# A change to a kernel

A Trainium2 kernel in raw Bass. Each change is traced through the code before it is run; then its result is given, and at the end why.

## The inputs

From the reference program:

~~~python
D_MODEL = 1024
BATCH = 1
SEQ = 256
DEPTH = 2
RNN_WIDTH = 1024
RNN_BLOCKS = 16
RNN_CONV = 4
LRU_C = 8.0
NSA_HEADS = 16
NSA_KV_HEADS = 4
HEAD_DIM = 64
GQA_REP = NSA_HEADS // NSA_KV_HEADS
CMP_BLOCK = 32
CMP_STRIDE = 16
CMP_HIDDEN = 128
SLC_BLOCK = 64
SLC_TOPK = 4
WINDOW = 256
Q_CHUNK = 64
FORCE_BONUS = 1.0e4
ROPE_THETA = 500000.0
ROPE_DIM = HEAD_DIM // 4
SC_WIDTH = D_MODEL
SC_CONV = 3
D_FF = 2816
FFN_CONV = 3
EPS = 1e-6
NEG = -1e30
AB_SPLITS = (RNN_WIDTH, RNN_WIDTH, NSA_HEADS * HEAD_DIM) + (NSA_KV_HEADS * HEAD_DIM,) * 6 + (3 * NSA_HEADS,)
AB_IN = sum(AB_SPLITS)
AB_MIX = RNN_WIDTH + NSA_HEADS * HEAD_DIM
GRID_W = 64
CTX_LEN = 256
MIX_W = D_MODEL
POOL_W = MIX_W // 2
POOL_GROUPS = 4
POOL_WINDOWS = (2, 4, 8, 16)
POOL_GC = POOL_W // POOL_GROUPS
MLA_HEADS = 8
QK_NOPE = 64
QK_ROPE = 32
V_HEAD = 64
Q_LORA = D_MODEL // 4
KV_LORA = D_MODEL // 4
IN_W = POOL_W + Q_LORA + KV_LORA + QK_ROPE
ROPE_AXIS = QK_ROPE // 2
ROPE_BASE = 10000.0
Q_BLOCK = 128
def setup_inputs(seed=0):
    out = dict(first_inputs(seed))
    for name, value in second_inputs(seed + 1).items():
        if name != "x":
            out[name + "_2"] = value
    return out
def setup_inputs(seed=0):
    import zlib
    import numpy as np
    out = dict(_drawn_inputs(seed))
    spreads = {}
    factors = {'norm_ffn_post': 3.023,
     'lru_b_r': 8.0,
     'lru_b_i': 6.581,
     'cmp_pe_k': 8.0,
     'cmp_pe_v': 7.321,
     'sc_conv_b': 5.784,
     'ffn_conv_b': 3.211,
     'ctx_2': 8.0,
     'c_ctx_2': 8.0,
     'ada_b_2': 3.625,
     'pool_scale_2': 50.67,
     'q_norm_2': 8.0,
     'q_up_2': 8.0,
     'kv_norm_2': 8.0,
     'kv_up_2': 5.479,
     'hy_conv_b_2': 8.0,
     'hy_fb1_2': 6.082,
     'hy_fb2_2': 5.454,
     'hy_fb3_2': 3.773,
     'hy_freq_2': 8.0}
    for name, (base, spread) in spreads.items():
        noise = np.random.default_rng([zlib.crc32(name.encode()), seed]).standard_normal(out[name].shape)
        drawn = base * np.exp(spread * noise) if base else spread * noise
        out[name] = __import__('jax').numpy.asarray(drawn.astype(out[name].dtype))
    for name, factor in factors.items():
        out[name] = (out[name] * factor).astype(out[name].dtype)
    return out
~~~

## The kernel

This version passes the check below. Parts that the changes do not touch are left out, as marked.

~~~python
import math
from contextlib import ExitStack
import numpy as np
import concourse.bass as bass
from concourse import mybir
F32 = mybir.dt.float32
U32 = mybir.dt.uint32
ALU = mybir.AluOpType
ACT = mybir.ActivationFunctionType
AX = mybir.AxisListType
P = 128
T = 256
D = 1024
KT = D // P
TILES = 32
CH = TILES * P
RING = 7
BANKS = 8
# ... lines 19 to 23 left out
EXPERTS, FE = 8, 3584
FEJ = FE // 512
# ... lines 26 to 31 left out
KIND = [SPLIT, THREE, SPLIT, SPLIT, THREE, SPLIT, FULL, QUARTERS]
# ... lines 33 to 38 left out
LOOP_AT = 6
# ... lines 40 to 42 left out
EXTRA = 5
# ... lines 44 to 48 left out
def column_plan():
    names = [("c", 8), ("c_ctx", 8), ("c2", 8), ("mod_b", 4 * 48),
# ... lines 51 to 58 left out
             ("late", EXPERTS), ("row_no", ROWS), ("tie", EXPERTS), ("ident", P), ("ones", P)]
# ... lines 60 to 64 left out
COL, NCOL = column_plan()
# ... lines 66 to 86 left out
def chunk_plan():
    kinds, open_tiles, waiting = [], 0, 0
    for s in stage_list():
# ... lines 90 to 95 left out
        for _ in range(s):
# ... lines 97 to 108 left out
MOE_BASE = len(KINDS)
N_TILES = sum(s for s in stage_list() if s != "D")
PARTS = 2 * 3 * FEJ
PLACES = 2 * RING + 5
PART = CH // 2
def loop_uses(place):
    return sum(n % PLACES == place for n in range(PARTS * LOOP_AT, PARTS * (LOOP_AT + 1)))
def turns_at(i, x, n, each=1):
    more, count = each * loop_uses(n % PLACES), each * (n // PLACES + 1)
    return more * x + (count - more if i > LOOP_AT else count)
# ... lines 119 to 124 left out
def lhs_tiles(w, width=P):
    k, m = w.shape
    return w.reshape(k // P, P, m // width, width).transpose(2, 0, 1, 3).reshape(-1, P, width)
# ... lines 128 to 168 left out
    half = 8
# ... lines 170 to 228 left out
def host_layout(a):
# ... lines 230 to 234 left out
    put("ident", np.eye(P, dtype=np.float32))
# ... lines 236 to 340 left out
    return {"stream": stream, "vecs": vec, "consts": host_consts(), "tables": np.ascontiguousarray(tables),
# ... lines 342 to 377 left out
    p, half = u // 2, u % 2
# ... lines 379 to 391 left out
def product_list():
    m = ("mod", None)
    out = [m, m, ("ssq", 0), m, m, ("modturn", 0)]
# ... lines 395 to 402 left out
    out += [("ssq", 1), ("ssq", 2)]
    out += ffn_products(0, True, 12) + [("ssq", 3), ("ssq", 4)]
# ... lines 405 to 407 left out
    out += [m, m, ("ssq", 5), ("ssq", 6)]
    out += ffn_products(1, True, 12) + [("ssq", 7)]
# ... lines 410 to 415 left out
    out += [("mean", 0), ("ssq", 8)] + ffn_products(2, False, 4) + [("mean", 1), ("ssq", 9)]
# ... lines 417 to 419 left out
    for half in range(2):
# ... lines 421 to 425 left out
    out += [("logits", 0), ("mean", 2), ("tokens", 0), ("tokens", 1), ("ssq", 10), ("logits", 1)]
    out += [("tokens", 2), ("tokens", 3), ("places", 0)]
    out += [("moeturn", j) for j in range(4)] + [("mean", 3), ("ssq", 11)]
# ... lines 429 to 442 left out
        self.sem = self.value = None
    def up(self, name):
        self.counts[name] = self.counts.get(name, 0) + 1
        self.sem, self.value = self.sems.sem(name), self.counts[name]
# ... lines 447 to 449 left out
        self.sem, self.value = self.bank_free[n % BANKS], n // BANKS + 1
# ... lines 451 to 453 left out
class Shared:
    def __init__(self, nc, ctx):
        self.nc, self.ctx, self.sems = nc, ctx, {}
    def sem(self, name):
        if name not in self.sems:
            self.sems[name] = self.ctx.enter_context(self.nc.semaphore(name))
        return self.sems[name]
    def sb(self, name, shape, dt=F32):
        return self.ctx.enter_context(self.nc.sbuf_tensor(name, shape, dt))
def build(nc, stream, vecs_d, consts_d, tables_d, x_d, ctx_d, out_d):
    with ExitStack() as ctx:
        s = Shared(nc, ctx)
        ring = s.sb("ring", [P, RING, CH])
        vecs = s.sb("vecs_sb", [P, NCOL])
        consts = s.sb("consts_sb", [P, NCONST])
        arena = s.sb("arena", [P, 7 * 2048])
        R = s.sb("R", [P, 3072])
# ... lines 471 to 481 left out
        s.psum = ctx.enter_context(nc.psum_tensor("psum", [P, BANKS, 512], F32))
# ... lines 483 to 485 left out
        def bank_of(name, j=0):
            return s.psum[:, PRODUCT[name, j] % BANKS, :]
# ... lines 488 to 494 left out
        def vec(name, i=0, n=1, rows=P):
            at = COL[name][0] + i
            return vecs[0:rows, at:at + n]
# ... lines 498 to 501 left out
        Y, SQ = feat(region(5)), feat(region(6))
        MIX = feat(region(2, 2))
        HID = feat(region(2, 3))
        XC, QRAW, QROT = feat(region(3)), feat(region(4)), feat(region(5))
        KCVC, KSKW = feat(region(3)), feat(R[:, 1024:2048])
# ... lines 507 to 568 left out
        before, head = small[:, 396:396 + SEATS], small[:, 406:408]
# ... lines 570 to 572 left out
        both = R[:, 60:60 + SPARE * COLS].rearrange("p (i c) -> p i c", c=COLS)
# ... lines 574 to 605 left out
        def _(sp):
# ... lines 607 to 610 left out
            with sp.Fori(1, n_chunks // RING) as i:
                for c in range(RING):
                    sp.wait_ge(s.sem(f"used{c}"), i)
                    src = stream[bass.ds(i * RING + c, 1), :, :].rearrange("a p n -> (a p) n")
                    sp.dma_start(ring[:, c, :], src).then_inc(s.sem(f"landed{c}"), 16)
# ... lines 616 to 619 left out
            def weight_part(i, x, k, src):
# ... lines 621 to 623 left out
                elif n < PLACES:
                    freed = [(product_ready, made("hconv", 3)), (product_ready, made("kim", 3)), (product_ready, made("ssq", 10)),
# ... lines 626 to 629 left out
                sp.dma_start(place(n), src).then_inc(s.sem(f"part_landed{n % PLACES}"), 16)
            for k in range(PARTS):
                weight_part(0, 0, k, stream[MOE_BASE + k // 2, :, k % 2 * PART:(k % 2 + 1) * PART])
            def expert_weights(i, x):
                e = sp.value_load(items[0:1, bass.ds(x + (i + 2 - (i > LOOP_AT)), 1)], min_val=0, max_val=EXPERTS - 1)
                for k in range(PARTS):
                    src = stream[bass.ds(e * (3 * FEJ) + (MOE_BASE + k // 2), 1), :, k % 2 * PART:(k % 2 + 1) * PART]
                    weight_part(i, x, k, src.rearrange("a p n -> (a p) n"))
            sp.wait_ge(s.sem("items_ready"), 1)
            n_loop = sp.value_load(items[0:1, 0:1], min_val=1, max_val=1 + EXTRA)
            for i in range(1, LOOP_AT):
                expert_weights(i, 0)
            with sp.Fori(0, n_loop) as x:
                expert_weights(LOOP_AT, x)
            for i in range(LOOP_AT + 1, EXPERTS):
                expert_weights(i, n_loop)
# ... lines 646 to 652 left out
        def _(eng):
# ... lines 654 to 656 left out
            ident, ones = vec("ident", 0, P), vec("ones", 0, P)
# ... lines 658 to 660 left out
            def turn(out, in_, rows=P, signal=None):
                ins = eng.transpose(out, in_, ident[0:rows, 0:rows])
                sign(ins, signal)
            def sign(ins, signal):
                if signal is not None:
                    ins.then_inc(s.sem(signal), 1)
                elif read:
                    ins.then_inc(s.sem(f"used{read.pop(0) % RING}"), 1)
            def bank(name, j=0):
                n = PRODUCT[name, j]
                assert (name, j) not in begun, (name, j)
                begun.add((name, j))
                if n >= BANKS:
                    eng.wait_ge(s.sem(f"bank_free{n % BANKS}"), n // BANKS)
                return s.psum[:, n % BANKS, :]
            def tiles(n=1, hold=False):
                t = state["tile"]
                c = P_CHUNKS[t // TILES]
                if t % TILES == 0:
                    eng.wait_ge(s.sem(f"landed{c % RING}"), 16 * (c // RING + 1))
                at = t % TILES
                assert at + n <= TILES
                state["tile"] += n
                if at + n == TILES and not hold:
                    read.append(c)
                return ring[:, c % RING, at * P:(at + n) * P]
            def release(pad=0):
                state["tile"] += pad
                assert state["tile"] % TILES == 0
                read.append(P_CHUNKS[state["tile"] // TILES - 1])
            def pair(name, j, src, kt=KT, ready=None, keep=False):
                b = bank(name, j)
                for m in range(2):
                    for k in range(kt):
                        w = tiles(hold=keep)
                        if ready is not None and m == 0:
                            eng.wait_ge(s.sem(ready[0]), ready[1] + k)
                        mm(b[:, m * T:(m + 1) * T], w, src[:, k, :], k == 0, k == kt - 1,
                           "product_ready" if m == 1 and k == kt - 1 else None)
            mods = [0]
            def one_row(n, first):
                return mod_cols[:, n:n + 2, :].rearrange("p a b -> p (a b)")[:, first:first + 32]
            def mod_sum():
                d = mods[0]
                mods[0] += 1
                c = D_CHUNKS[d]
                b = bank("mod", d)
                row = 11 - d % 12
                if d in DIRECT:
                    eng.wait_ge(s.sem(f"landed{c % RING}"), 16 * (c // RING + 1))
                    w = ring[:, c % RING, :]
                    for k in range(KT):
                        for q in range(4):
                            at = k * 512 + q * P
                            mm(b[32 * q:32 * q + 32, 0:P], one_row((0 if d < 24 else KT) + k, row), w[:, at:at + P],
                               k == 0, k == KT - 1, "product_ready" if k == KT - 1 and q == 3 else None)
                    read.append(c)
                else:
                    eng.wait_ge(s.sem(f"used{c % RING}"), c // RING + 1)
                    for q in range(4):
                        mm(b[32 * q:32 * q + 32, 0:P], one_row(2 * KT, row), mod_acc[:, d % 2, q * P:(q + 1) * P],
                           signal="product_ready" if q == 3 else None)
            def mod_turn(i):
# ... lines 724 to 731 stand in the diff
                       "product_ready" if k == kt - 1 else None)
            def held_tiles(n):
                out = []
                for _ in range(n):
                    c = P_CHUNKS[state["tile"] // TILES]
                    ends = state["tile"] % TILES == TILES - 1
                    out.append((tiles(hold=True), c if ends else None))
                return out
            def last_use(entry):
                w, c = entry
                if c is not None:
                    read.append(c)
                return w
            def split_end(name, whole, src, kt, between, early=lambda: None):
                groups = (8 - 2 * whole) // 4
                held = []
                for half in range(2):
                    step = 0
                    for g in range(groups):
                        b = bank(name, whole + half * groups + g)
                        for m in range(4):
                            for k in range(kt):
                                if half == 0:
                                    held += held_tiles(1)
                                    if step == 8:
                                        early()
                                elif step in between:
                                    between[step]()
                                w = last_use(held[step]) if half else held[step][0]
                                mm(b[:, m * P:(m + 1) * P], w, src[:, k, half * P:(half + 1) * P], k == 0, k == kt - 1,
                                   "product_ready" if m == 3 and k == kt - 1 else None)
                                step += 1
            def split_begin(items, src, first, second, between):
                banks, held = [], []
                for half in range(2):
                    step = 0
                    for n, (name, j) in enumerate(items):
                        if half == 0:
                            banks.append(bank(name, j))
                        for m in range(2):
                            for k in range(KT):
                                if half == 0:
                                    held += held_tiles(1)
                                    if step in between:
                                        between[step]()
                                if n == 0 and m == 0:
                                    sem, base = second if half else first
                                    eng.wait_ge(s.sem(sem), base + k)
                                w = last_use(held[step]) if half else held[step][0]
                                at = m * T + half * P
# ... lines 782 to 789 stand in the diff
            def mean_sums(n, half, count):
                mean, ssq = ("mean", "ssq") if half else ("mean_first", "ssq_first")
                return {16: lambda: half_sum(mean, n, half, count), 36: lambda: half_sum(ssq, 8 + n, half, count + 1)}
            def norm_sums(n, half, count):
                name = "ssq" if half else "ssq_first"
                return {4: lambda: half_sum(name, n, half, count), 32: lambda: half_sum(name, n + 1, half, count + 1)}
            def pair_down(tag, j):
                b = bank(f"down{tag}", j)
                for m in range(2):
                    for k in range(FT):
                        w = tiles()
                        if j == 0 and m == 0 and k % 2 == 0:
                            eng.wait_ge(*drained(f"up{tag}", k // 2))
                        mm(b[:, m * T:(m + 1) * T], w, HID[:, k, :], k == 0, k == FT - 1,
                           "product_ready" if m == 1 and k == FT - 1 else None)
            def sin_layer(j):
                rows = 33 if j == 0 else 64
                rhs = vec("z_t", 0, T, 33) if j == 0 else sines[:, (j - 1) % 2, :]
                if j:
                    eng.wait_ge(s.sem("sine"), j)
                mm(bank("sin", j)[0:64, 0:T], vec("fw", 64 * j, 64, rows), rhs, signal="product_ready")
            def feed_forward(tag, mods_here, h_base):
                sums = mean_sums(0, 1, 17) if tag == 2 else norm_sums(4 * tag + 1, 1, 8 * tag + 3)
                split_begin([(f"{n}{tag}", j) for j in range(2) for n in ("gate", "up")], H,
                            ("h_first", 16 * tag + 1), ("h_ready", h_base + 1), sums)
                for j in range(FT // 2):
                    if j >= 2:
                        pair(f"gate{tag}", j, H)
                        pair(f"up{tag}", j, H)
                    if 0 <= j - 1 < mods_here:
                        mod_sum()
                    if tag == 2 and j in SIN_AT:
                        sin_layer(SIN_AT[j])
                    if tag and j == 7:
                        mod_turn(2 + tag)
                for j in range(2):
                    pair_down(tag, j)
                    if (j == 0 and mods_here >= 11) or (j == 1 and mods_here == 12):
                        mod_sum()
            def gather(h, w):
                for k in range(4):
                    for a in range(2):
                        m = 4 * h + k
                        mm_plain(s.psum[:, 6 + h, k * P:k * P + w], TOK[:, a, m * P:(m + 1) * P],
                                 sel[:, a, 0:w], a == 0, a == 1, "moe_gathered" if k == 3 and a else None)
            read_by_turn = []
            lo, hi = slice(0, HALF), slice(HALF, P)
            quarters = [slice(QUARTER * c, QUARTER * (c + 1)) for c in range(4)]
            def expert(i, x):
                kind, base = KIND[i], i - (i > LOOP_AT)
                def upto(per_item, more):
                    return per_item * x + (per_item * base + more)
                def landed(chunk, part):
                    n = PARTS * i + 2 * chunk + part
                    eng.wait_ge(s.sem(f"part_landed{n % PLACES}"), turns_at(i, x, n, 16))
                    return place(n), f"part_used{n % PLACES}"
                def turn_hidden(u, read):
                    eng.wait_ge(s.sem("moe_h"), upto(FEJ, u + 1))
                    turns = COLUMNS[kind] // P
                    for f in range(turns):
                        ins = eng.transpose(s.psum[:, 2 * (u % 2), f * P:(f + 1) * P],
                                            moe_h[:, u % 2, f * P:(f + 1) * P], ident)
                        if u and read and turns == 1:
# ... lines 853 to 857 left out
                for q in range(FEJ + 2):
                    if q < FEJ:
                        if q == 0:
                            eng.wait_ge(s.sem("moe_acc"), upto(4, 2))
                        elif q == 1:
                            eng.wait_ge(s.sem("moe_acc"), upto(4, 4))
                        else:
                            eng.wait_ge(s.sem("moe_turned"), upto(FEJ, q - 1))
                        for up in range(2):
                            b = s.psum[:, 2 * (q % 2) + up, :]
# ... lines 868 to 898 left out
                    if q == 0:
                        if kind is QUARTERS:
                            read_by_turn.append(used)
                            for a in range(2):
                                for c in range(4):
                                    mm_plain(s.psum[quarters[c], 6, a * P:(a + 1) * P], sel[:, a, 0:QUARTER], ident, True, True,
                                             "sel_turned" if a and c == 3 else None)
                        else:
                            eng.transpose(s.psum[:, 6, 0:P], sel[:, 0, :], ident).then_inc(s.sem(used), 1)
                            eng.transpose(s.psum[:, 6, P:2 * P], sel[:, 1, :], ident).then_inc(s.sem("sel_turned"), 1)
# ... lines 909 to 912 left out
                    if q >= 2:
                        u = q - 2
                        ht = moe_ht[:, u % 2, :]
                        for part in range(2):
# ... lines 917 to 919 left out
                            for f in range(2 * part, 2 * part + 2):
# ... lines 921 to 923 left out
                                if kind is FULL:
                                    h = ht[:, f * P:(f + 1) * P]
                                    mm_plain(s.psum[:, 4, :], h, left, first, last, None)
                                    mm_plain(s.psum[:, 5, :], h, right, first, last, done)
                                elif kind is not QUARTERS:
                                    h = ht[:, (f % 2) * P + (f // 2) * HALF:(f % 2) * P + (f // 2 + 1) * HALF]
                                    mm_plain(s.psum[lo, 4, :], h, left, first, last, None)
                                    mm_plain(s.psum[hi, 4, :], h, right, first, last, done if kind is SPLIT else None)
                            if kind in (THREE, QUARTERS):
                                for f in range(2 * part, 2 * part + 2):
                                    h = ht[:, COLUMNS[kind] - P + f * QUARTER:COLUMNS[kind] - P + (f + 1) * QUARTER]
                                    for c in range(4):
                                        at = f % 2 * D + c * T
                                        mm_plain(s.psum[quarters[c], 5, 0:T], h, w[:, at:at + T], u == 0 and f == 0,
# ... lines 938 to 944 left out
                for a in range(2 if kind is not QUARTERS else 0):
                    for n in range(2):
                        if a == 0:
                            eng.wait_ge(s.sem("moe_y"), upto(2, 2 if kind is THREE else n + 1))
                        if kind is not SPLIT:
                            rows = slice(0, SLOTS[kind])
                            mm_plain(s.psum[:, 2 * a + n, :], sel_t[rows, a * P:(a + 1) * P],
                                     YG[rows, n * 512:(n + 1) * 512], True, True, "moe_out")
                        else:
                            rows = (lo, hi)[n]
                            mm_plain(s.psum[:, 2 * a + n, :], sel_t[rows, a * P:(a + 1) * P],
                                     YG[rows, 0:512], True, True, "moe_out")
                if kind is QUARTERS:
                    eng.wait_ge(s.sem("moe_y"), upto(2, 2))
                    for a in range(2):
                        for c in range(4):
                            mm_plain(s.psum[:, 4 * a + c, 0:T], sel_t[quarters[c], a * P:(a + 1) * P],
# ... lines 962 to 973 left out
            col_sums("ssq", 0, SQ, "sq_ready", 0)
# ... lines 975 to 977 left out
            for j in range(4):
                pair("xr", j, H, ready=("h_ready", 1) if j == 0 else None)
# ... lines 980 to 1019 left out
            for j in range(6):
# ... lines 1021 to 1024 left out
                src = QRAW[:, 2 * j:2 * j + 2, :] if j < 4 else KSKW[:, 2 * (j - 4):2 * (j - 4) + 2, :]
                mm(bank("rope", j), const("rope_r"), src, signal="product_ready")
# ... lines 1027 to 1038 left out
            def nsa_scores(p):
                for u in (2 * p, 2 * p + 1):
                    m, half, _, _, a = nsa_unit(u)
# ... lines 1042 to 1044 left out
                for u in (2 * p, 2 * p + 1):
                    a = u // 2 % 2
                    mm(feat(bank_of("nsa_scores", u))[:, :, a * P:(a + 1) * P], ident,
# ... lines 1048 to 1065 left out
            for name, n in nsa_order()[2:]:
# ... lines 1067 to 1071 left out
                if name == "nsa_cturn":
                    if n == 0:
                        eng.wait_ge(s.sem("cmp_probs"), 2)
                    for q in range(4):
                        _, _, _, h, a = nsa_unit(4 * n + q)
                        turn(b[0:NCMP, q * P:(q + 1) * P], cx[:, a, h, :], signal="product_ready" if q == 3 else None)
                elif name == "nsa_turn":
                    eng.wait_ge(s.sem("probs"), n + 1)
                    a = n // 2 % 2
                    blocks = [(w, kt) for w in range(2) for kt in range(a + 1)]
                    for i, (w, kt) in enumerate(blocks):
                        turn(b[:, i * P:(i + 1) * P], t4[:, n % 4, w * T + kt * P:w * T + (kt + 1) * P],
                             signal="product_ready" if i == len(blocks) - 1 else None)
                else:
                    a = n % 2
                    blocks = [(w, kt) for w in range(2) for kt in range(a + 1)]
                    eng.wait_ge(*drained("nsa_turn", 2 * n))
                    eng.wait_ge(*drained("nsa_turn", 2 * n + 1))
                    for i, (w, kt) in enumerate(blocks):
                        for half in range(2):
                            g = nsa_unit(2 * n + half)[2]
                            mm(b[64 * half:64 * half + 64, 0:P], V[:, kt, w * T + g * HD:w * T + (g + 1) * HD],
# ... lines 1094 to 1120 left out
            split_end("down1", 2, HID, FT, {4: lambda: half_sum("ssq_first", 7, 0, 13)})
            wp = tiles(32, hold=True)
            for a in range(2):
                b = bank("poolp", a)
                for k in range(KT):
                    if a == 0 and k == 4:
                        half_sum("ssq", 7, 1, 14)
                    sem, base = ("h_ready", 33) if a else ("h_first", 25)
                    eng.wait_ge(s.sem(sem), base + k)
# ... lines 1130 to 1133 left out
            wkv = [tiles(KT, hold=True) for _ in range(2)]
            b = [bank("kvlat", m) for m in range(2)]
            for part, src in enumerate((H, HCX)):
                if part:
                    eng.wait_ge(s.sem("h_ready"), 48)
                for m in range(2):
                    for k in range(KT):
                        mm(b[m][:, part * T:(part + 1) * T], wkv[m][:, k * P:(k + 1) * P], src[:, k, :], k == 0, k == KT - 1,
# ... lines 1142 to 1145 left out
            for part, src in enumerate((H, HCX)):
                for k in range(KT):
                    mm(b[0:ROPE, part * T:(part + 1) * T], wkr[:, k * ROPE:(k + 1) * ROPE], src[:, k, :], k == 0, k == KT - 1,
# ... lines 1149 to 1176 left out
            for kt in range(4):
                b = bank("vm", kt)
                for k in range(2):
                    mm(b, KVL[:, k, kt * P:(kt + 1) * P], wvm[:, k * 512:(k + 1) * 512], k == 0, k == 1,
# ... lines 1181 to 1200 left out
            for name, u in mla_order():
# ... lines 1202 to 1210 left out
                elif name == "mla_turn":
                    eng.wait_ge(s.sem("mla_probs"), u + 1)
                    for kt in range(4):
                        turn(b[:, kt * P:(kt + 1) * P], t4[:, u % 4, kt * P:(kt + 1) * P],
                             signal="product_ready" if kt == 3 else None)
                else:
                    eng.wait_ge(*drained("mla_turn", 2 * u + 1))
                    for kt in range(4):
                        for a in range(2):
                            mm(b[a * VH:(a + 1) * VH, 0:P], VM[:, kt, u * VH:(u + 1) * VH],
                               mla_pt[:, (2 * u + a) % 4, kt * P:(kt + 1) * P], kt == 0, kt == 3,
                               "product_ready" if a and kt == 3 else None)
            eng.wait_ge(*drained("poolo", 1))
            eng.wait_ge(*drained("mla_value", MH - 1))
            split_end("mixout", 0, MIXM, KT, mean_sums(0, 0, 15))
            feed_forward(2, 4, 48)
            split_end("down2", 2, HID, FT, mean_sums(1, 0, 19))
            split_begin([("hx1", 0), ("hv", 0), ("hx0", 0), ("hx1", 1)], H, ("h_first", 41), ("h_ready", 57), mean_sums(1, 1, 21))
            wf = tiles(16)
            eng.wait_ge(s.sem("sine"), 3)
            def filters(js):
                for j in js:
                    a, n = j // 4, j % 4
                    mm(bank("filt", j), sines[:, 0, a * P:(a + 1) * P], wf[0:64, n * 512:(n + 1) * 512],
                       signal="product_ready")
            filters(range(4))
            pair("hv", 1, H, keep=True)
            filters(range(4, 8))
            release()
            pair("hx0", 1, H)
            for j in range(2, 4):
                for name in ("hx1", "hv", "hx0"):
                    pair(name, j, H)
            for j in range(4):
                b = bank("wturn", j)
                eng.wait_ge(s.sem("w_ready"), j + 1)
                for i in range(4):
                    turn(b[:, i * P:(i + 1) * P], WF[:, 2 * j + i // 2, (i % 2) * P:(i % 2 + 1) * P],
                         signal="product_ready" if i == 3 else None)
            eng.wait_ge(s.sem("dft_tables"), 16)
            eng.wait_ge(*drained("wturn", 3))
            for half in range(2):
                for f in range(4):
                    b = bank("vspec", 4 * half + f)
                    for a in range(2):
                        mm(b, FWD[:, a, f * P:(f + 1) * P], WTOK[:, a, half * 512:(half + 1) * 512], a == 0, a == 1,
                           "product_ready" if a else None)
                eng.wait_ge(s.sem("filter_split"), 4)
                for i in range(2):
                    b = bank("kre", 2 * half + i)
                    for a in range(2):
                        mm(b, FWD[:, a, i * P:(i + 1) * P], EVEN[2 * a + half], a == 0, a == 1,
                           "product_ready" if a else None)
                    b = bank("kim", 2 * half + i)
                    for a in range(2):
                        si = FWD[:, a, 3 * P:4 * P] if i else FIRST[:, a, 0:P]
                        mm(b, si, ODD[2 * a + half], a == 0, i == 1 and a == 1,
                           "product_ready" if i and a else None)
                    if i == 0:
                        for a in range(2):
                            mm(b, FIRST[:, a, P:2 * P], EVEN[2 * a + half], False, a == 1,
                               "product_ready" if a else None)
            for half in range(2):
                eng.wait_ge(s.sem("spectrum"), 2 * half + 2)
                for j in range(2):
                    b = bank("hconv", 2 * half + j)
                    for i in range(2):
                        for f in range(4):
                            m = 2 * j + i
                            mm(b[:, i * T:(i + 1) * T], VS[half][:, f, m * P:(m + 1) * P], INV[:, f, :], f == 0, f == 3,
                               "product_ready" if i and f == 3 else None)
            eng.wait_ge(s.sem("hy_mixed"), 4)
            split_end("hyout", 0, WF, KT, mean_sums(2, 0, 23))
# ... lines 1284 to 1289 stand in the diff
                    mm(b[:, 0:EXPERTS], H[:, k, a * P:(a + 1) * P], vec("router", k * EXPERTS, EXPERTS), k == 0, k == KT - 1,
                       "product_ready" if k == KT - 1 else None)
            def tokens(a):
                for j in (2 * a, 2 * a + 1):
                    b = bank("tokens", j)
                    for i in range(4):
# ... lines 1296 to 1304 stand in the diff
            eng.wait_ge(s.sem("chosen_ready"), 2)
            mm(b[:, 0:8], const("earlier"), chosen[:, 0, :])
            mm(b[:, 8:16], ones, chosen[:, 0, :], True, False)
            mm(b[:, 8:16], const("earlier"), chosen[:, 1, :], False, True)
            mm(b[:, 16:24], ones, chosen[:, 0, :], True, False)
# ... lines 1310 to 1315 stand in the diff
            for i in range(LOOP_AT):
                expert(i, 0)
            eng.wait_ge(s.sem("items_ready"), 1)
            n_loop = eng.value_load(items[0:1, 0:1], min_val=1, max_val=1 + EXTRA)
            with eng.Fori(0, n_loop) as x:
                expert(LOOP_AT, x)
            for i in range(LOOP_AT + 1, EXPERTS):
                expert(i, n_loop)
            eng.wait_ge(s.sem("moe_xg"), 2 * n_loop + 2 * EXPERTS - 2)
# ... lines 1325 to 1337 stand in the diff
            own = Count(s, bank_free)
            eng.dma_start(vecs[:, :], vecs_d).then_inc(s.sem("vecs_loaded"), 16)
            eng.dma_start(X, x_d).then_inc(s.sem("x_loaded"), 16)
            eng.wait_ge(s.sem("vecs_loaded"), 16)
            eng.wait_ge(s.sem("cleared"), 1)
            def f(out, in_, func=ACT.Copy, **kw):
                return eng.activation(out, in_, func, **kw)
            def halves(b):
                return feat(b)
            def pre_norm(n, layer, half, x_stage):
                for j in range(4):
                    if x_stage:
                        eng.wait_ge(s.sem("x1_ready"), 4 * (x_stage - 1) + j + 1)
                    f(SQ[:, 2 * j:2 * j + 2, :], X[:, 2 * j:2 * j + 2, :], ACT.Square).then_inc(own.up("sq_ready"), 1)
                eng.wait_ge(product_ready, made("ssq", 2 * n))
                b = bank_of("ssq", 2 * n)
                f(rstd[:, 0:T], b[:, 0:T], ACT.Sqrt, scale=1.0 / D, bias=eps_rms).then_inc(own.frees("ssq", 2 * n), 1)
                eng.wait_ge(s.sem("scale_made"), 1)
                for k in range(KT):
                    eng.wait_ge(s.sem("normed"), 8 * n + k + 1)
                    f(H[:, k, :], H[:, k, :], ACT.Identity, scale=scale_a[:, k:k + 1],
                          bias=modv[:, layer, 24 * half + k:24 * half + k + 1]).then_inc(own.up("h_ready"), 1)
            def root(name, n, half, eps):
                eng.wait_ge(product_ready, made(name, n))
                f(rstd[:, half * P:(half + 1) * P], bank_of(name, n)[:, 0:P], ACT.Sqrt, scale=1.0 / D,
                  bias=eps).then_inc(own.frees(name, n), 1)
            def out_whole(n, name, j):
                eng.wait_ge(product_ready, made(name, j))
                b = bank_of(name, j)
                f(SQ[:, 2 * j:2 * j + 2, :], halves(b), ACT.Square).then_inc(own.up("squared"), 1)
                if j == 0:
                    eng.wait_ge(s.sem("shift_made"), n // 2 + 1)
                for i in range(2):
                    k = 2 * j + i
                    ins = f(Y[:, k, :], b[:, i * T:(i + 1) * T], ACT.Copy, scale=shift_c[:, k:k + 1])
                ins.then_inc(own.frees(name, j), 1)
            def out_half(n, name, whole, half):
                groups, h = (8 - 2 * whole) // 4, slice(half * P, (half + 1) * P)
                for g in range(groups):
                    j, k0 = whole + half * groups + g, 2 * whole + 4 * g
                    eng.wait_ge(product_ready, made(name, j))
                    b = feat(bank_of(name, j), P)
                    f(SQ[:, k0:k0 + 4, h], b, ACT.Square).then_inc(own.up("squared"), 1)
                    if j == 0:
                        eng.wait_ge(s.sem("shift_made"), n // 2 + 1)
                    for i in range(4):
                        k = k0 + i
                        ins = f(Y[:, k, h], b[:, i, :], ACT.Copy, scale=shift_c[:, k:k + 1])
                    ins.then_inc(own.frees(name, j), 1)
            def norms_by_half(n, name, whole, layer, to):
                for j in range(whole):
                    out_whole(n, name, j)
                for half in range(2):
                    h, sums = slice(half * P, (half + 1) * P), "ssq" if half else "ssq_first"
                    out_half(n, name, whole, half)
                    root(sums, n, half, eps_rms)
                    for g in range(2):
                        eng.wait_ge(s.sem("x1_ready" if half else "x1_first"), 2 * (n // 2) + g + 1)
                        f(SQ[:, 4 * g:4 * g + 4, h], X[:, 4 * g:4 * g + 4, h], ACT.Square).then_inc(own.up("squared"), 1)
                    root(sums, n + 1, half, eps_rms)
                    for k in range(KT):
                        eng.wait_ge(s.sem("normed_last" if half else "normed_first"), 2 * (n // 2) + k // 4 + 1)
                        f(H[:, k, h], H[:, k, h], ACT.Identity, scale=scale_a[:, k:k + 1],
                          bias=modv[:, layer, 24 * to + k:24 * to + k + 1]).then_inc(own.up("h_ready" if half else "h_first"), 1)
            def last_norm_by_half(n, name, whole):
                for j in range(whole):
                    out_whole(n, name, j)
                for half in range(2):
# ... lines 1406 to 1409 left out
                    root("ssq" if half else "ssq_first", n, half, eps_rms)
# ... lines 1411 to 1416 left out
            def layer_norm_by_half(n, name, whole, layer, gate_at):
# ... lines 1418 to 1427 left out
                for half in range(2):
# ... lines 1429 to 1439 left out
                    for g in range(2):
                        eng.wait_ge(s.sem("centred_last" if half else "centred_first"), 2 * n + g + 1)
                        f(SQ[:, 4 * g:4 * g + 4, h], X[:, 4 * g:4 * g + 4, h], ACT.Square).then_inc(own.up("squared"), 1)
                    root("ssq" if half else "ssq_first", 8 + n, half, eps_ln)
# ... lines 1444 to 1478 left out
            def last_norm():
                for j in range(4):
                    eng.wait_ge(s.sem("centred"), j + 1)
                    f(SQ[:, 2 * j:2 * j + 2, :], X[:, 2 * j:2 * j + 2, :], ACT.Square).then_inc(own.up("sq_ready"), 1)
                eng.wait_ge(product_ready, made("ssq", 11))
                b = bank_of("ssq", 11)
                f(rstd[:, 0:T], b[:, 0:T], ACT.Sqrt, scale=1.0 / D, bias=eps_ln).then_inc(own.frees("ssq", 11), 1)
# ... lines 1486 to 1489 left out
            def modulate(dst, src, coef, scale, shift):
                eng.wait_ge(s.sem("coef"), coef)
                eng.wait_ge(own.sem, own.value)
                for k in range(KT):
                    f(dst[:, k, :], src[:, k, :], ACT.Identity, scale=scale[:, k:k + 1],
# ... lines 1495 to 1564 left out
            def nsa_turned(p):
                for n in (2 * p, 2 * p + 1):
                    width = 2 * (p % 2 + 1) * P
                    eng.wait_ge(product_ready, made("nsa_turn", n))
                    f(nsa_pt[:, n % 4, 0:width], bank_of("nsa_turn", n)[:, 0:width]).then_inc(own.frees("nsa_turn", n), 1)
# ... lines 1570 to 1687 left out
            def gathered(first, w):
                for h in range(2):
                    eng.wait_ge(s.sem("moe_gathered"), first + h)
                    f(XG[:, 4 * h:4 * h + 4, 0:w], s.psum[:, 6 + h, :].rearrange("p (k t) -> p k t", t=P)[:, :, 0:w]).then_inc(s.sem("moe_xg"), 1)
            def expert(i, x):
                kind, base = KIND[i], i - (i > LOOP_AT)
                def upto(per_item, more):
                    return per_item * x + (per_item * base + more)
                n = COLUMNS[kind]
                def turned(u):
                    eng.wait_ge(s.sem("moe_t"), upto(FEJ, u + 1))
                    f(moe_ht[:, u % 2, 0:n], s.psum[:, 2 * (u % 2), 0:n]).then_inc(s.sem("moe_turned"), 1)
                for q in range(FEJ + 1):
                    if q == 1:
                        turned(0)
                    if q < FEJ:
                        eng.wait_ge(s.sem("moe_gu"), upto(FEJ, q + 1))
                        f(moe_s[:, q % 2, 0:n], s.psum[:, 2 * (q % 2), 0:n], ACT.Silu).then_inc(s.sem("moe_silu"), 1)
                    if q == 0:
                        eng.wait_ge(s.sem("sel_turned"), upto(1, 1))
                        f(sel_t, s.psum[:, 6, 0:T]).then_inc(s.sem("sel_t_ready"), 1)
# ... lines 1709 to 1712 left out
                if kind is QUARTERS:
                    f(YG[:, 0:T], s.psum[:, 5, 0:T]).then_inc(s.sem("moe_y"), 2)
                elif kind is FULL:
                    for n in range(2):
                        f(YG[:, n * 512:(n + 1) * 512], s.psum[:, 4 + n, :]).then_inc(s.sem("moe_y"), 1)
                elif kind is THREE:
                    for n in range(2):
                        half = slice(n * HALF, (n + 1) * HALF)
                        ins = f(YG[0:HALF, n * 512:(n + 1) * 512], s.psum[half, 4, :])
                    ins.then_inc(s.sem("moe_y"), 1)
                elif kind is SPLIT:
                    f(YG[:, 0:512], s.psum[:, 4, :]).then_inc(s.sem("moe_y"), 2)
# ... lines 1725 to 1732 left out
            n_loop = eng.value_load(items[0:1, 0:1], min_val=1, max_val=1 + EXTRA)
            with eng.Fori(0, n_loop) as x:
                expert(LOOP_AT, x)
            for i in range(LOOP_AT + 1, EXPERTS):
                expert(i, n_loop)
            last_norm()
        @block.vector
        def _(eng):
# ... lines 1741 to 1800 left out
            def pre_norm(n, layer, half, gain):
                if n:
                    eng.wait_ge(s.sem("h_ready"), 8 * n)
                eng.wait_ge(*drained("ssq", 2 * n))
# ... lines 1805 to 1812 left out
            def sum_squares(h, count):
                squares[0] += count
                eng.wait_ge(s.sem("squared"), squares[0])
                tt(SQ[:, 0:4, h], SQ[:, 0:4, h], SQ[:, 4:8, h], ALU.add).then_inc(own.up("dve_step"), 1)
                eng.wait_ge(own.sem, own.value)
                tt(SQ[:, 0:2, h], SQ[:, 0:2, h], SQ[:, 2:4, h], ALU.add).then_inc(own.up("sq_summed"), 1)
# ... lines 1819 to 1831 left out
            def last_norm_by_half(n, name, whole, layer, gain):
# ... lines 1833 to 1838 left out
                for half in range(2):
                    h = slice(half * P, (half + 1) * P)
                    sum_squares(h, 1 if half else 3)
                    eng.wait_ge(*drained("ssq" if half else "ssq_first", n))
# ... lines 1843 to 1845 left out
            def norms_by_half(n, name, whole, layer, gain, to_layer, to, to_gain):
# ... lines 1847 to 1853 left out
                for half in range(2):
                    h = slice(half * P, (half + 1) * P)
                    sums = "ssq" if half else "ssq_first"
# ... lines 1857 to 1940 left out
            def layer_norm_by_half(n, name, whole, layer, half_at, spare=None):
# ... lines 1942 to 1949 left out
                for half in range(2):
# ... lines 1951 to 1956 left out
                    tt(SQ[:, 0:4, h], X[:, 0:4, h], X[:, 4:8, h], ALU.add).then_inc(own.up("dve_step"), 1)
                    eng.wait_ge(own.sem, own.value)
                    tt(SQ[:, 0:2, h], SQ[:, 0:2, h], SQ[:, 2:4, h], ALU.add).then_inc(own.up("sq_summed"), 1)
                    product = ("mean" if half else "mean_first"), n
                    eng.wait_ge(product_ready, made(*product))
                    mean = t4[:, 0, 0:P]
                    ts(mean, bank_of(*product)[:, 0:P], 1.0 / D).then_inc(own.frees(*product), 1)
                    eng.wait_ge(own.sem, own.value)
                    for g in range(2):
                        xs = X[:, 4 * g:4 * g + 4, h]
                        tt(xs, xs, over(mean, 4), ALU.subtract).then_inc(own.up("centred_last" if half else "centred_first"), 1)
# ... lines 1968 to 1970 left out
                    eng.wait_ge(*drained("ssq" if half else "ssq_first", 8 + n))
# ... lines 1972 to 1976 left out
            def last_norm():
# ... lines 1978 to 1986 left out
                eng.wait_ge(product_ready, made("mean", 3))
                b = bank_of("mean", 3)
                mean = t4[:, 0, 0:T]
                ts(mean, b[:, 0:T], 1.0 / D).then_inc(own.frees("mean", 3), 1)
                eng.wait_ge(own.sem, own.value)
                for j in range(4):
                    xs = X[:, 2 * j:2 * j + 2, :]
                    tt(xs, xs, over(mean, 2), ALU.subtract).then_inc(own.up("centred"), 1)
                eng.wait_ge(*drained("ssq", 11))
# ... lines 1996 to 2016 left out
            for _ in range(4):
# ... lines 2018 to 2050 left out
            for _ in range(4):
# ... lines 2052 to 2079 left out
            for _ in range(4):
# ... lines 2081 to 2083 left out
            for j in range(6):
# ... lines 2085 to 2087 left out
                src = (QRAW if j < 4 else KSKW)[:, n:n + 2, :]
# ... lines 2089 to 2092 left out
                tt(dst, src, over(const("rope_cos"), 2)).then_inc(own.up("dve_step"), 1)
# ... lines 2094 to 2107 left out
            def nsa_scale(p):
# ... lines 2109 to 2113 left out
                for u in us:
                    _, _, _, h, a = nsa_unit(u)
# ... lines 2116 to 2203 left out
            for kt in range(4):
                eng.wait_ge(product_ready, made("vm", kt))
                b = bank_of("vm", kt)
                eng.tensor_copy(VM[:, kt, :], b).then_inc(own.frees("vm", kt), 1)
# ... lines 2208 to 2342 left out
            ts(small[:, 63:64], small[:, 0:1], 1.0).then_inc(s.sem("moe_acc"), 4)
# ... lines 2344 to 2385 left out
            eng.wait_ge(s.sem("moe_acc"), 4)
            eng.wait_ge(s.sem("items_ready"), 1)
            def expert(i, x):
                kind, base, fixed = KIND[i], i - (i > LOOP_AT), i < LOOP_AT
                def upto(per_item, more):
                    return per_item * x + (per_item * base + more)
                n = COLUMNS[kind]
                for q in range(FEJ):
                    eng.wait_ge(s.sem("moe_silu"), upto(FEJ, q + 1))
                    tt(moe_h[:, q % 2, 0:n], moe_s[:, q % 2, 0:n], s.psum[:, 2 * (q % 2) + 1, 0:n]).then_inc(s.sem("moe_h"), 1)
                    if q == 0:
                        place, comb = place_now, comb_now
                        if fixed:
                            place, comb = table[:, base + 1, 0:4], table[:, base, 4:6]
                        else:
                            eng.tensor_copy(comb_now, table[:, bass.ds(x + base, 1), 4:6].rearrange("p a b -> p (a b)")).then_inc(s.sem("comb_now"), 1)
                        if i < EXPERTS - 1:
                            if not fixed:
                                eng.tensor_copy(place_now, table[:, bass.ds(x + (base + 1), 1), 0:4].rearrange("p a b -> p (a b)")).then_inc(s.sem("place_now"), 1)
                                eng.wait_ge(s.sem("place_now"), x + (base - LOOP_AT + 1))
# ... lines 2406 to 2408 left out
                if not fixed:
                    eng.wait_ge(s.sem("comb_now"), x + (base - LOOP_AT + 1))
                if kind is THREE:
                    last = PARTS * (i + 1) - 1
                    eng.wait_ge(s.sem(f"part_used{last % PLACES}"), turns_at(i, x, last))
                    for c in range(4):
                        ins = eng.tensor_copy(YG[HALF:HALF + QUARTER, c * T:(c + 1) * T],
                                              s.psum[c * QUARTER:(c + 1) * QUARTER, 5, 0:T])
                    ins.then_inc(s.sem("moe_y"), 1)
                for a in range(2):
                    for n in range(2):
                        eng.wait_ge(s.sem("moe_out"), upto(4, 2 * a + n + 1))
                        part, y = ACC[:, a, n * 512:(n + 1) * 512], s.psum[:, 2 * a + n, :]
                        if kind is QUARTERS:
                            part, y = feat(part), s.psum[:, 4 * a + 2 * n:4 * a + 2 * n + 2, 0:T]
                        stt(part, y, comb[:, a:a + 1], part).then_inc(s.sem("moe_acc"), 1)
                eng.wait_ge(s.sem("moe_acc"), upto(4, 8))
            for i in range(LOOP_AT):
                expert(i, 0)
            n_loop = eng.value_load(items[0:1, 0:1], min_val=1, max_val=1 + EXTRA)
            with eng.Fori(0, n_loop) as x:
                expert(LOOP_AT, x)
            for i in range(LOOP_AT + 1, EXPERTS):
                expert(i, n_loop)
# ... lines 2433 to 2446 left out
~~~

## The check

Each version is built for the chip and then run in the instruction-level simulator with its race detector on. The run must end, and the outputs must be finite and agree with the reference within bounds. A version can fail by a data race, a semaphore race, a deadlock, NaN or inf, wrong values, a read of memory that it has not written, or a refusal by the build. The simulator fills memory that was never written with NaN and refuses most reads of bytes that still belong to an earlier tile.

## Change 1, to the kernel above

~~~diff
--- before.py
+++ after.py
@@ -724,8 +724,12 @@
                 b = bank("modturn", i)
                 eng.wait_ge(*drained("mod", MOD_ENDS[i]))
                 turn(b[:, 0:P], mod_rows[:, MOD_ENDS[i] // 12 % 2, :], signal="product_ready")
-            def col_sums(name, j, src, ready, base, kt=KT, width=T):
+            def unread_passes(b, n):
+                for _ in range(n):
+                    eng.matmul(b, ident, vecs[:, 0:512], start=True, stop=True)
+            def col_sums(name, j, src, ready, base, kt=KT, width=T, unread=0):
                 b = bank(name, j)
+                unread_passes(b, unread)
                 for k in range(kt):
                     eng.wait_ge(s.sem(ready), base + k // 2 + 1)
                     mm(b[:, 0:width], ones, src[:, k, :], k == 0, k == kt - 1,
@@ -782,8 +786,9 @@
                                 mm(banks[n][:, at:at + P], w, src[:, k, half * P:(half + 1) * P], k == 0, k == KT - 1,
                                    "product_ready" if half and m == 1 and k == KT - 1 else None)
                                 step += 1
-            def half_sum(name, n, half, count):
+            def half_sum(name, n, half, count, unread=0):
                 b = bank(name, n)
+                unread_passes(b, unread)
                 eng.wait_ge(s.sem("sq_summed"), count)
                 for k in range(2):
                     mm(b[:, 0:P], ones, SQ[:, k, half * P:(half + 1) * P], k == 0, k == 1, "product_ready" if k else None)
@@ -1284,6 +1289,7 @@
             release(TILES - state["tile"] % TILES)
             def logits(a):
                 b = bank("logits", a)
+                unread_passes(b, 6 * a)
                 for k in range(KT):
                     sem, base = ("h_ready", 65) if a else ("h_first", 49)
                     eng.wait_ge(s.sem(sem), base + k)
@@ -1296,9 +1302,9 @@
                         turn(b[:, i * P:(i + 1) * P], H[:, 4 * (j % 2) + i, a * P:(a + 1) * P],
                              signal="product_ready" if i == 3 else None)
             logits(0)
-            half_sum("mean", 2, 1, 25)
+            half_sum("mean", 2, 1, 25, 5)
             tokens(0)
-            half_sum("ssq", 10, 1, 26)
+            half_sum("ssq", 10, 1, 26, 5)
             logits(1)
             tokens(1)
             b = bank("places")
@@ -1310,6 +1316,7 @@
             mm(b[:, 16:24], ones, chosen[:, 1, :], False, True, "product_ready")
             for n in range(PRODUCT["places", 0] - BANKS + 1, PRODUCT["places", 0] + 1):
                 eng.wait_ge(s.sem(f"bank_free{n % BANKS}"), n // BANKS + 1)
+            unread_passes(s.psum[:, 6, :], 3)
             eng.wait_ge(s.sem("sel_made"), 1)
             for h in range(2):
                 gather(h, SLOTS[KIND[0]])
@@ -1325,13 +1332,15 @@
             for j in range(4):
                 b = bank("moeturn", j)
                 if j == 0:
+                    eng.wait_ge(s.sem("moe_acc"), 4 * n_loop + 4 * EXPERTS - 3)
+                    unread_passes(s.psum[:, 0, :], 4)
                     eng.wait_ge(s.sem("moe_acc"), 4 * n_loop + 4 * EXPERTS)
                 for i in range(4):
                     m, a = 2 * j + i // 2, i % 2
                     turn(b[:, i * P:(i + 1) * P], ACC[:, a, m * P:(m + 1) * P],
                          signal="product_ready" if i == 3 else None)
             col_sums("mean", 3, X, "z_ready", 0)
-            col_sums("ssq", 11, SQ, "sq_ready", 4)
+            col_sums("ssq", 11, SQ, "sq_ready", 4, unread=4)
             assert len(begun) == len(PRODUCT), len(begun)
         @block.scalar
         def _(eng):
~~~

### Trace

1. The hunks in order.
- Hunk 1 adds `unread_passes(b, n)`: n matmuls of `ident` by `vecs[:, 0:512]` into b, with `start=True, stop=True` and no increment. `col_sums` gains `unread=0`.
- Hunk 2 gives `half_sum` the same parameter, with the passes between `bank(name, n)` and the `sq_summed` wait.
- Hunk 3 puts `6 * a` passes into the bank of `logits`.
- Hunk 4 gives ("mean", 2) and ("ssq", 10) five passes each.
- Hunk 5 puts three passes into PSUM bank 6 before the `sel_made` wait.
- Hunk 6 adds a wait on `moe_acc` at `4 * n_loop + 4 * EXPERTS - 3`, four passes into bank 0, and four passes before ("ssq", 11).

2. Operand legality. `ident` is 128x128 fp32 in SBUF, the moving operand is 128x512 fp32 in SBUF, and the output is 512 fp32 in PSUM, which is 2048 bytes, exactly one bank. The Trainium skill's PSUM page allows one matmul output of up to 512 fp32 columns in one bank. Does `vecs` have 512 columns? Indexed use already shows z_t with 256, fw with 192, mod_b with 192, ident with 128 and ones with 128, so the slice lies inside `[P, NCOL]`.

3. Are those bytes written before the first pass? `eng.dma_start(vecs[:, :], vecs_d).then_inc(s.sem("vecs_loaded"), 16)` fills the whole tensor, all partitions, in one DMA. The tensor queue's own wait lies in lines left out, but `ident` and `ones` come out of that same DMA and are read by PE from the first `col_sums` onward, far ahead of every new pass. No printed line writes a column of `vecs` afterwards. The pass results are never consumed in any case.

4. Hidden state of the helpers. Does a pass disturb the chunk bookkeeping? `sign(ins, None)` pops an entry of `read` and increments `used`. The passes call `eng.matmul` directly, so nothing is popped. The `release(...)` entry before `logits` still goes to the first unsigned `mm`. No pass increments `product_ready`, so `made(...)` values stay as they were.

5. ("mean", 2) and ("ssq", 10). `bank()` first runs `eng.wait_ge(s.sem(f"bank_free{n % BANKS}"), n // BANKS)`, so the product eight earlier has been drained before the first pass writes. The passes fill all 512 columns, then `mm(b[:, 0:P], ones, ..., k == 0, ...)` starts afresh. Does the garbage get added in? The passes set the written-bits, but k = 0 starts a group, which clears the bits of the bank and overwrites columns 0:128; k = 1 adds to that. The reader takes `[:, 0:P]` after `product_ready`, whose increment is on the k = 1 matmul. MATMULs complete in program order, so the passes are finished by then. The sums are untouched.

6. `logits(0)` makes zero passes and `logits(1)` makes six, after its own `bank` wait. Columns 0:8 start afresh at k = 0 and accumulate to k = 7. The other columns hold pass data, and no printed line reads them. Issue order (logits 0, mean 2, tokens 0 and 1, ssq 10, logits 1, tokens 2 and 3, places) still matches `product_list`.

7. Bank 6 before `sel_made`. Who may still read bank 6? The loop above it waits `bank_free` for products places-7 to places. Counting backward, these are places, tokens 3, tokens 2, logits 1, ssq 10, tokens 1, tokens 0, mean 2: eight consecutive numbers, hence all eight banks, each at `n // BANKS + 1`, meaning that product itself is freed. The reader lines of places and logits are partly left out, so that their free sits on the last read is taken from the naming and from the printed readers, where it does. Next, `gather(0, ...)` writes bank 6 with `a == 0` as start, immediately followed by its own a = 1, per k. A start for k = 1 clears bits over the bank, but k = 0 is already complete. ACT reads bank 6 only after `moe_gathered`. That access is covered.

8. The early `moe_acc` wait, by numbers. The initial `ts(...)` adds 4. Experts run 6 + n_loop + 1 times at 4 each. Before the last expert the value is 4 + 4(6 + n_loop) = 28 + 4 n_loop; at the end 32 + 4 n_loop. The new threshold is 29 + 4 n_loop: exactly one `stt` of the last expert. With n_loop = 1 this is 33 of 36; with n_loop = 6, 53 of 56. Reachable, so no hang.

9. Which banks has that one `stt` finished with? KIND[7] is QUARTERS, so for a = 0, n = 0 the operand is `s.psum[:, 4 * a + 2 * n:4 * a + 2 * n + 2, 0:T]`, banks 0 and 1. The three remaining `stt` read banks 2-3, 4-5 and 6-7. Could a pass into bank 0 collide with one of them? The skill says two engines on different banks do not collide, and bank 0 is in none of those ranges. The increment is on the `stt` itself, so its read is complete.

10. Other users of bank 0 at that point. ACT reads it through `turned(6)`, 2 * (6 % 2) = 0, and through `Silu` at q = 6; PE's own later moe_out matmuls overwrote bank 0, and the DVE `stt` of step 9 waited on `moe_out`, after the hidden products that depend on those copies. `moe_xg` is waited on before. Is the threshold met by another increment? All printed `moe_acc` increments come from the vector queue, which is strict FIFO, and the expert code already waits at `upto(4, 2)`.

11. `moeturn` after the passes. The full wait remains ahead of the first `turn`, so ACC and the other banks are guarded as before. If a `moeturn` bank is 0, PE overwrites 512 columns after the passes, in order.

12. ("ssq", 11). It is number places + 6; the one eight earlier is places - 2, freed before the experts. Its bank differs from those of moeturn 0-3 and mean 3 (six consecutive numbers), so the readers of those never meet the four passes. The full `moe_acc` value has been seen, so the last expert's readers are gone. k = 0 starts afresh on `[:, 0:T]`.

13. Weighing. No semaphore count changes, every pass lies behind the wait that frees its bank, and every following group starts with a clear. The riskiest access is the pass into bank 0 while DVE still works on the last expert; the QUARTERS slice `4 * a + 2 * n`, with the threshold of 29 + 4 n_loop, closes it. The left-out readers of places and logits leave a small residue of doubt. The forecast is a pass.

Verdict before the run: it passes the check (chance of passing: 94 in 100).

### Result

The version passed the check. It also gave the right result on a Trainium2 chip.

## Why change 1 passed

A near version failed with a data race:

~~~text
PsumBankConflict: PSUM bank conflict (core 0): DVE READ(psum) and the earlier PE WRITE(psum) both use PSUM bank 6, partitions 0-31, and nothing orders them: the earlier instruction is PE instruction #8656 and engine DVE is only synchronized with PE instructions through #8651.
Prior Instruction I-12648 :  PE Matmult out=[dt.float32@psum_set+3072:[[4096, 128], [1, 512]]] in=[dt.float32@vecs_sb_set:[[1890, 128], [1, 512]], dt.float32@vecs_sb_set+1634:[[1890, 128], [1, 128]]] start_tensor_calc=True stop_tensor_calc=True tile_size=(128, 128) tile_position=(0, 0) 
[cut]
~~~

From that version to this one:

~~~diff
--- before.py
+++ after.py
@@ -725,4 +725,7 @@
                 eng.wait_ge(*drained("mod", MOD_ENDS[i]))
                 turn(b[:, 0:P], mod_rows[:, MOD_ENDS[i] // 12 % 2, :], signal="product_ready")
+            def unread_passes(b, n):
+                for _ in range(n):
+                    eng.matmul(b, ident, vecs[:, 0:512], start=True, stop=True)
             def col_sums(name, j, src, ready, base, kt=KT, width=T, unread=0):
                 b = bank(name, j)
@@ -784,7 +787,4 @@
                                    "product_ready" if half and m == 1 and k == KT - 1 else None)
                                 step += 1
-            def unread_passes(b, n):
-                for _ in range(n):
-                    eng.matmul(b, ident, vecs[:, 0:512], start=True, stop=True)
             def half_sum(name, n, half, count, unread=0):
                 b = bank(name, n)
@@ -1333,5 +1333,6 @@
                 b = bank("moeturn", j)
                 if j == 0:
-                    unread_passes(b, 5)
+                    eng.wait_ge(s.sem("moe_acc"), 4 * n_loop + 4 * EXPERTS - 3)
+                    unread_passes(s.psum[:, 0, :], 4)
                     eng.wait_ge(s.sem("moe_acc"), 4 * n_loop + 4 * EXPERTS)
                 for i in range(4):
~~~

The riskiest spot is the set of passes issued while DVE is still combining the last expert. `KIND[7]` is QUARTERS, and DVE reads `s.psum[:, 4 * a + 2 * n:4 * a + 2 * n + 2, 0:T]`: banks 0-1, 2-3, 4-5, then 6-7.

The near version issued `unread_passes(b, 5)` with b the bank of ("moeturn", 0), ahead of the full `moe_acc` wait. Its message shows output `psum_set+3072`; 3072 / 512 = 6, and the other passes into bank 6 stand unchanged in the version that passed, so the matmul is one of these five and b is bank 6. DVE's fourth `stt` reads that bank, which makes it the likely partner, since the message, as shown, is cut before the DVE instruction. The `bank_free` wait inside `bank` does not help, because the experts use banks directly.

This version passes into bank 0 after `eng.wait_ge(s.sem("moe_acc"), 4 * n_loop + 4 * EXPERTS - 3)`. Before the last expert the count is 28 + 4 n_loop, so 29 + 4 n_loop means its first `stt`, the reader of banks 0-1, has completed. The other three never read bank 0. The full wait still precedes the transposes into bank 6.

The deciding rule, that two engines must not use one bank × quadrant unordered, is on the Trainium skill's PSUM page, and the message enforces it.

The trace in hindsight. The forecast was right, for the right cause. Steps 8 and 9 decided it: 29 + 4 n_loop of 32 + 4 n_loop is one `stt`, and that one reads banks 0 and 1. 

Step 7 leaned partly on left-out readers of places and logits. The near message narrows that: ("moeturn", 0) is bank 6, so places is bank 5, and bank 6 before `sel_made` last held ("mean", 2), whose printed `ts(mean, ...)` frees it. The 1890-element row of `vecs_sb_set` in the message settles step 2's column question. The run settles that the added passes left the outputs right.

To carry over. When result-free matmuls are added to fill a wait, work out which PSUM bank they write and which engine may still read it, and check that the semaphore value waited on counts that bank's last reader. The product's own `bank_free` wait does not cover code that uses banks directly.
